# A change to a kernel

A Trainium2 kernel in raw Bass. Each change is traced through the code before it is run; then its result is given, and at the end why.

## The inputs

From the reference program:

~~~python
D_MODEL = 1024
BATCH = 1
SEQ = 1024
DEPTH = 1
CHUNK = 64
CONV_CH = D_MODEL // 2
CONV_WIDTH = 31
RET_HEADS = 8
RET_DV = (D_MODEL // 2) // RET_HEADS
RET_DK = RET_DV // 2
D_MIX = CONV_CH + RET_HEADS * RET_DV
N_MEM = 256
XATTN_HEADS = 4
XATTN_HEAD_DIM = D_MODEL // XATTN_HEADS
D_FF = 4 * D_MODEL
ROPE_BASE = 10000.0
EPS = 1e-6
IN_SPLITS = (CONV_CH, CONV_CH, RET_HEADS * RET_DK, RET_HEADS * RET_DK, RET_HEADS * RET_DV, RET_HEADS * RET_DV)
D_IN = sum(IN_SPLITS)
GRID_W = 64
CTX_LEN = 256
N_HEADS = 8
N_KV_HEADS = 2
HEAD_DIM = 64
GQA_GROUP = N_HEADS // N_KV_HEADS
ATT_WIDTH = N_HEADS * HEAD_DIM
KV_WIDTH = N_KV_HEADS * HEAD_DIM
CONV_WIDTH_2 = D_MODEL - ATT_WIDTH
CONV_GROUPS = 8
CONV_K = 3
WINDOW = 128
BLOCK = 128
ROPE_THETA = 10000.0
N_EXPERTS = 16
EC_CAPACITY_FACTOR = 2
D_EXPERT = 1024
IN_WIDTH = ATT_WIDTH + 2 * KV_WIDTH + 3 * CONV_WIDTH_2
_drawn_inputs = setup_inputs
def setup_inputs(seed=0):
    out = dict(first_inputs(seed))
    for name, value in second_inputs(seed + 1).items():
        if name != "x":
            out[name + "_2"] = value
    return out
def setup_inputs(seed=0):
    import zlib
    import numpy as np
    out = dict(_drawn_inputs(seed))
    spreads = {}
    factors = {'norm_mix_w': 2.868,
     'conv_b': 3.204,
     'conv_ln_w': 5.297,
     'conv_ln_b': 6.616,
     'ret_gn_w': 6.232,
     'norm_xattn_w': 8.0,
     'norm_mem_w': 8.0,
     'norm_mlp_w': 3.073,
     'ctx_2': 3.867,
     'b_ada_2': 4.615,
     'sink_2': 8.0,
     'g_ffn_2': 3.066}
    for name, (base, spread) in spreads.items():
        noise = np.random.default_rng([zlib.crc32(name.encode()), seed]).standard_normal(out[name].shape)
        drawn = base * np.exp(spread * noise) if base else spread * noise
        out[name] = __import__('jax').numpy.asarray(drawn.astype(out[name].dtype))
    for name, factor in factors.items():
        out[name] = (out[name] * factor).astype(out[name].dtype)
    return out
~~~

## The kernel

This version passes the check below. Parts that the changes do not touch are left out, as marked.

~~~python
from contextlib import ExitStack
import numpy as np
import concourse.bass as bass
from concourse import mybir
from concourse.alu_op_type import AluOpType as ALU
ACT = mybir.ActivationFunctionType
F32 = mybir.dt.float32
F32R = mybir.dt.float32r
BF16 = mybir.dt.bfloat16
I32 = mybir.dt.int32
U32 = mybir.dt.uint32
AX = mybir.AxisListType.X
P = 128
S = 1024
D = 1024
NT = S // P
# ... lines 17 to 20 left out
HR, DK, DV = 8, 32, 64
MEM = 256
XH, XD = 4, 256
# ... lines 24 to 32 left out
CI = 0
CO = CI + P
CF = CO + P
CM = CF + 16
CC2 = CM + 2 * P
# ... lines 38 to 49 stand in the diff
    c[:, CO:CO + P] = 1.0 / CC
    c[:, CF:CF + 16] = (10000.0 ** (-np.arange(16) / 16.0)).astype(np.float32)
    i = np.arange(P)
    c[:, CM:CM + P] = np.where(i[None, :] >= i[:, None], 0.0, BIG)
    c[:, CM + P:CM + 2 * P] = np.where(i[None, :] <= i[:, None], 0.0, BIG)
# ... lines 55 to 62 left out
    r = np.zeros((P, RPERS), np.float64)
    g = 1.0 - 2.0 ** (-5.0 - np.arange(HR))
    scale = DK ** -0.5
    for h in range(HR):
        m = g[h] ** np.abs(i[:, None] - i[None, :]) * ((i[:, None] // 64) <= (i[None, :] // 64))
        r[:, RM + h * P:RM + (h + 1) * P] = m * scale
        rows = slice(32 * (h % 4), 32 * (h % 4) + 32)
# ... lines 70 to 76 stand in the diff
          norm_xattn_w, norm_mem_w, xq_w, xkv_w, xo_w, norm_mlp_w, mlp_up_w, mlp_down_w, norm_f_w,
          c_2, ctx_2, c_ctx_2, w_ada_2, b_ada_2, g_mix_2, w_in_2, conv_w_2, sink_2, w_out_2, g_ffn_2,
          w_router_2, w_gate_2, w_up_2, w_down_2, g_final_2, consts, rconsts, out):
    mod_d = nc.dram_tensor("mod_rows", (2, 6 * D), F32, kind="Internal").ap()
# ... lines 81 to 84 left out
    K = 1024
    O_RAW, O_WH, O_WL = BASE, BASE + 16 * K, BASE + 32 * K
    O_AH, O_AL = BASE + 48 * K, BASE + 80 * K
    O_R = BASE + 112 * K
    O_S = O_R + 80 * K + 512
    O_T = O_S + 7 * K + 256
    def at(name, shape, dt, off):
        return nc.alloc_sbuf_tensor_at(name, shape, dt, offset=off)
# ... lines 93 to 106 left out
    VT = at("vectors_T", [P, 4, 37], F32, o); o += 608
# ... lines 108 to 119 left out
    YC = at("conv_out", [P, 4, S], F32, O_R + 16 * K + 512)
    QK = at("ret_qk", [P, NT, 512], F32, O_R + 32 * K + 512)
    V = at("ret_v", [P, NT, 512], F32, O_R + 48 * K + 512)
    G = at("ret_gate", [P, NT, 512], F32, O_R + 64 * K + 512)
    SQ = at("conv_squares", [P, 4, S], F32, O_R)
    CH = at("conv_hi", [P, 4, S], F32R, O_R + 16 * K + 512)
    CL = at("conv_lo", [P, 4, S], F32R, O_R)
# ... lines 127 to 129 left out
    CS1 = at("cos_sin", [P, 2, NT, 16], F32, o); o += 1024
    RT = at("rope_tmp", [P, 4, 256], F32, o); o += 4096
    o_state = o
    ANG = at("angle", [P, NT, 16], F32, o)
# ... lines 134 to 148 stand in the diff
    o = O_AL
    QKT = at("ret_qk_T", [P, 4, P], F32, o); o += 2048
    QBD = at("ret_q_heads", [P, 2, 4, P], F32, o); o += 4096
    QX = at("ret_q_decayed", [P, 2, 2, P], F32, o); o += 2048
    KZ = at("ret_k_decayed", [P, 2, 256], F32, o); o += 2048
    ST = at("ret_scores", [P, 8, P], F32, o); o += 4096
# ... lines 155 to 163 left out
    XM = at("x_max", [P, 16, 2], F32, O_R + 32 * K)
    XL = at("x_sum", [P, 16, 2], F32, O_R + 32 * K + 128)
    KX = at("x_k_T", [P, 8, MEM], F32, O_R + 32 * K + 512)
    VX = at("x_v", [P, 2, D], F32, O_R + 40 * K + 512)
    PX = at("x_probs", [P, 2, 512], F32, O_T)
# ... lines 169 to 226 left out
    BK = [PAIR[i // 2][:, 512 * (i % 2):512 * (i % 2 + 1)] for i in range(8)]
    with ExitStack() as stack:
        def sem(name):
            return stack.enter_context(nc.semaphore(name))
        w_raw = [sem("w_raw0"), sem("w_raw1")]
        w_hi, w_ready, w_used = sem("w_hi_made"), sem("w_ready"), sem("w_used")
        acc_ready, acc_act, acc_dve = sem("acc_ready"), sem("acc_free_act"), sem("acc_free_dve")
        nm_sd, nm_xn, nm_tp, nm_hi, nm_lo = (sem(s) for s in ("nm_sd", "nm_xn", "nm_tp", "nm_hi", "nm_lo"))
        nm_sq = sem("nm_sq")
        cst_in, x_in, vec_in, gain_in = sem("cst_in"), [sem(f"x_in{t}") for t in range(NT)], sem("vec_in"), sem("gain_in")
        dve_link, act_link, pool_link = sem("dve_link"), sem("act_link"), sem("pool_link")
        links = {"dve": 0, "act": 0, "pool": 0}
        def dlink(ins):
            links["dve"] += 1
            ins.then_inc(dve_link, 1)
            nc.vector.wait_ge(dve_link, links["dve"])
# ... lines 243 to 253 left out
        T_QK, T_V, T_G = plan(8, "d"), plan(8, "a"), plan(8, "a")
# ... lines 255 to 263 left out
        B_IN, B_WO, B_XQ, B_KV, B_XR, B_XO, B_ML = 0, 5, 7, 8, 12, 13, 15
# ... lines 265 to 267 left out
        for b_, n_ in ((B_IN, T_C + 8), (1, T_C + 16), (2, T_QK + 8), (3, T_V + 8), (4, T_G + 8), (B_WO, T_WO + 8),
                       (B_WO + 1, T_WO + 16), (B_KV, T_MK + 4), (B_KV + 1, T_MK + 8), (B_KV + 2, T_MV + 2),
# ... lines 270 to 282 left out
        def w_source(b, half):
            def cols(w, lo, n=512):
                return w[:, lo:lo + n].rearrange("(k p) n -> p k n", p=P)[:, 4 * half:4 * half + 4, :], n
            if b < 2:
                return [cols(w_in, CC * a + 256 * b, 256)[0] for a in range(2)], 512
            if b < B_WO:
                return cols(w_in, CC * b)
            if b < B_XQ:
                return cols(w_out, 512 * (b - B_WO))
# ... lines 292 to 300 left out
        def sp_load(b, half, src, width=512, when=None):
# ... lines 302 to 308 left out
        def split_hi(b, off=0, width=512):
            for j in range(4):
                half = j // 2
                if j % 2 == 0:
                    nc.scalar.wait_ge(w_raw[half], off * 16 + 16 * (b + 1) + 16 * min(b + 1, 2))
                if b >= 1 and j < 3:
                    nc.scalar.wait_ge(w_used, off * 3 + 3 * (b - 1) + j + 1)
                elif b >= 1:
                    nc.scalar.wait_ge(acc_ready, off * 12 + LAST[b - 1] + 1)
                nc.scalar.activation(WH[:, 2 * j:2 * j + 2, 0:width], raw[:, half, 2 * (j % 2):2 * (j % 2) + 2, 0:width],
                                     ACT.Copy).then_inc(w_hi, 1)
        def split_lo(b, off=0, width=512):
            for j in range(4):
                nc.vector.wait_ge(w_hi, off * 4 + 4 * b + j + 1)
                nc.vector.tensor_tensor(WL[:, 2 * j:2 * j + 2, 0:width],
                                        raw[:, j // 2, 2 * (j % 2):2 * (j % 2) + 2, 0:width],
                                        WH[:, 2 * j:2 * j + 2, 0:width], ALU.subtract).then_inc(w_ready, 1)
        def mm3(o_, lh, ll, rh, rl, start, stop):
            nc.tensor.matmul(o_, lh, rh, start=start, stop=False)
# ... lines 328 to 334 stand in the diff
            for t in range(lo, hi):
                n = n0 + t - lo
                if before:
                    before(t)
# ... lines 339 to 343 left out
                for k in range(8):
                    if t == lo and k % 2 == 0:
# ... lines 346 to 348 left out
                    if t == hi - 1 and k in (1, 3, 5):
# ... lines 350 to 353 left out
        def gemm_features(b, n0, before=None, after=None, off=0):
# ... lines 355 to 369 left out
        def norm_stats(i, src, junk=None):
            if i >= 2:
                nc.scalar.wait_ge(nm_tp, 2 * (i - 1))
            nc.scalar.activation(XN[:, i % 2, :] if junk is None else junk, src, ACT.Square,
                                 accum_out=SS[:, i:i + 1]).then_inc(nm_sq, 1)
            nc.scalar.wait_ge(nm_sq, i + 1)
            nc.scalar.activation(SD[:, i:i + 1], SS[:, i:i + 1], ACT.Sqrt, bias=EPSC[:, 0:1],
                                 scale=1.0 / D).then_inc(nm_sd, 1)
        def norm_rows(i, src, shift=None, gain=GAIN):
            nc.vector.wait_ge(nm_sd, i + 1)
            dlink(nc.vector.reciprocal(RS[:, i:i + 1], SD[:, i:i + 1]))
            r = nc.vector.scalar_tensor_tensor(out=XN[:, i % 2, :], in0=src, scalar=RS[:, i:i + 1], in1=gain[:, :],
                                               op0=ALU.mult, op1=ALU.mult)
            if shift is not None:
                dlink(r)
# ... lines 385 to 396 left out
        def norm_hi(i, dst):
            for hb in range(2):
                q = 2 * i + hb
                nc.scalar.wait_ge(nm_tp, q + 1)
                nc.scalar.activation(dst[:, 4 * hb:4 * hb + 4, :], BK[4 + q % 4][:, :].rearrange("p (c n) -> p c n", c=4),
                                     ACT.Copy).then_inc(nm_hi, 1)
        def norm_lo(i, hi, dst):
            for hb in range(2):
                q = 2 * i + hb
                nc.vector.wait_ge(nm_hi, q + 1)
                nc.vector.tensor_tensor(dst[:, 4 * hb:4 * hb + 4, :],
                                        BK[4 + q % 4][:, :].rearrange("p (c n) -> p c n", c=4),
                                        hi[:, 4 * hb:4 * hb + 4, :], ALU.subtract).then_inc(nm_lo, 1)
# ... lines 410 to 413 left out
        def plain_stats(j, src):
            if j >= 1:
                nc.scalar.wait_ge(pl_sd, j)
            nc.scalar.activation(JUNK[:, :], src, ACT.Square, accum_out=SS[:, 44 + j:45 + j]).then_inc(pl_sq, 1)
            nc.scalar.wait_ge(pl_sq, j + 1)
            nc.scalar.activation(SD[:, 44 + j:45 + j], SS[:, 44 + j:45 + j], ACT.Sqrt, bias=EPSC[:, 0:1],
                                 scale=1.0 / D).then_inc(pl_sd, 1)
        def plain_rows(j, rows):
            nc.vector.wait_ge(pl_sd, j + 1)
            dlink(nc.vector.reciprocal(RS[:, 44 + j:45 + j], SD[:, 44 + j:45 + j]))
            nc.vector.scalar_tensor_tensor(out=rows, in0=rows, scalar=RS[:, 44 + j:45 + j], in1=GF[:, :],
                                           op0=ALU.mult, op1=ALU.mult).then_inc(pl_x, 1)
        def residual_act(b, n0, ni, last=True):
            split_hi(b + 1)
            for t in range(NT):
                if t == 7 and last:
                    split_hi(b + 2)
# ... lines 431 to 435 left out
        def residual_dve(b, n0, ni, gain_count, loaded=None):
            for half in range(2):
                if half == 1:
                    nc.vector.wait_ge(gain_in, gain_count)
                for t in range(NT):
                    if t == 7:
                        split_lo(b + half + 1)
# ... lines 443 to 460 left out
        ada_in = [sem("ada_in0"), sem("ada_in1")]
        bias_in, mod_made, mod_out = sem("bias_in"), sem("mod_made"), [sem("mod_out0"), sem("mod_out1")]
        ada_n, ada_free, ada_acc = sem("ada_products"), sem("ada_piece_used"), sem("ada_acc")
        c_tp, c_silu = sem("c_transposed"), sem("c_silu")
        vt_sb = sem("vectors_ready")
        pad_done = sem("pad_done")
        trig = sem("trig_ready")
        conv_n = sem("conv_ops")
        ret_tp, ret_qx, ret_k, ret_kz = sem("ret_qk_T"), sem("ret_q_decayed"), sem("ret_k_copied"), sem("ret_kz")
        ret_s, ret_st, ret_y, ret_kv, ret_state = (sem(s) for s in ("ret_s", "ret_masked", "ret_y_sum", "ret_kv_sum", "ret_state_new"))
# ... lines 471 to 478 stand in the diff
            sem("xa_" + s) for s in ("scores", "max", "exp", "probs", "probs_T", "copied", "out", "hi", "lo"))
        u_sq, u_hi, u_lo = sem("hidden_squared"), sem("hidden_hi_made"), sem("hidden_lo_made")
        mod_in, gain_made = sem("mod_rows_in"), sem("gain_made")
        wr_in, gt2_in = sem("router_w_in"), sem("gate_row2_in")
        pl_sq, pl_sd, pl_x = sem("final_sum"), sem("final_rms"), sem("final_rows")
        x_saved = sem("x_saved")
        rt_tp, rt_cp, kz_zero = sem("rot_transposed"), sem("rot_copied"), sem("k_zeroed")
        u2_pad, c2_n, c2_hi, c2_lo = sem("short_conv_pad"), sem("short_conv_ops"), sem("short_conv_hi"), sem("short_conv_lo")
        at_s, at_m, at_e, at_t, at_c, at_o, at_on, at_ot, at_hi, at_lo = (
            sem("wa_" + s) for s in ("scores", "max", "exp", "probs_T", "copied", "out", "normed", "out_T", "hi", "lo"))
        h2_out, x3_out = [sem("h2_out0"), sem("h2_out1")], sem("x3_out")
        x3_new, rt_r, rt_m, rt_e, rt_a, rt_at, rt_ac = (
            sem("router_" + s) for s in ("x", "sum", "max", "exp", "aff", "aff_T", "aff_copied"))
        tk, tk_tp, tk_out = sem("topk"), sem("topk_T"), sem("topk_out")
        ew_in, ew_half = [sem(f"expert_w_in{i}") for i in range(6)], [sem(f"expert_w_half{i}") for i in range(3)]
        xs_in, y_out, y_free = sem("expert_rows_in"), sem("expert_out_stored"), sem("expert_out_free")
        ex_xl = sem("ex_rows_lo")
        W_SPLIT = 4 * (B_W2 + 2)
        ex_xt, ex_xc, ex_g, ex_sg, ex_u, ex_he, ex_ht, ex_hc, ex_d, ex_y, ex_gv = (
            sem("ex_" + s) for s in ("rows_T", "rows_copied", "gate", "silu", "up", "hidden", "hidden_T", "hidden_copied",
                                     "down", "out", "gate_col"))
        fin_out = sem("final_out")
        block = stack.enter_context(nc.Block())
        @block.sync
        def _(sp):
# ... lines 504 to 515 left out
            load_blocks(1, B_WO)
            load_blocks(B_WO, B_ML)
# ... lines 518 to 569 left out
        def _(pool):
# ... lines 571 to 580 left out
                pool.dma_start(POS[:, :], positions[0].rearrange("(t p) -> p t", p=P)).then_inc(vec_in, 16)
            row(SINK[:, :], sink_2[0], vec_in)
            for v in range(2):
                pool.dma_start(mod_d[v:v + 1, :], b_ada_2).then_inc(bias_in, 16)
# ... lines 585 to 592 stand in the diff
            row(GNW[:, :], ret_gn_w, ret_in)
# ... lines 594 to 605 stand in the diff
                    pool.wait_ge(ret_k, t + 2)
                    if t >= 2:
                        pool.wait_ge(ret_y, t)
                    pool.tensor_tensor(QX[:, (t + 1) % 2, :, :], QKT[:, 0:2, :],
# ... lines 610 to 622 stand in the diff
            row(GAIN[:, :], norm_mem_w, gain_in)
            pool.wait_ge(xa_lo, 16)
            row(GAIN[:, :], norm_mlp_w, gain_in)
            pool.wait_ge(nm_tp, 2 * N_B2)
# ... lines 627 to 711 left out
        def _(act):
            act.wait_ge(pad_done, 1)
            for t in range(NT):
# ... lines 715 to 718 left out
                if t == 4:
                    split_hi(0)
            norm_hi(N_MIX + 7, a_hi(7))
            act.wait_ge(c_tp, 1)
            act.activation(CS[:, :, :], BK[2][:, 0:16].rearrange("p (a k) -> p a k", a=2), ACT.Silu).then_inc(c_silu, 1)
            def sigmoid_half(i):
                c, part, h = CONV_ORDER[i]
                if part == "b":
                    act.wait_ge(acc_ready, T_C + i + 1)
                    act.activation(YC[:, c, h * 512:(h + 1) * 512], acc(T_C + i)[:, :], ACT.Sigmoid).then_inc(acc_act, 1)
            for i in range(7):
                sigmoid_half(i)
            split_hi(1)
# ... lines 732 to 735 left out
            split_hi(2)
            split_hi(3)
            for t in range(NT):
                if t == 7:
                    split_hi(4)
                act.wait_ge(acc_ready, T_V + t + 1)
                for h in range(HR):
                    c = slice(DV * h, DV * (h + 1))
                    i_ = act.activation(V[:, t, c], acc(T_V + t)[:, c], ACT.Copy, accum_out=VS[:, 0, h:h + 1])
                alink(i_)
                alink(act.activation(VS[:, 1, :], VS[:, 0, :], ACT.Copy, scale=-1.0 / DV))
                for h in range(HR):
                    c = slice(DV * h, DV * (h + 1))
                    i_ = act.activation(V[:, t, c], acc(T_V + t)[:, c], ACT.Identity, bias=VS[:, 1, h:h + 1])
                i_.then_inc(acc_act, 1)
            for t in range(NT):
                act.wait_ge(acc_ready, T_G + t + 1)
                act.activation(G[:, t, :], acc(T_G + t)[:, :], ACT.Silu).then_inc(acc_act, 1)
            def ret_copy(t):
                act.wait_ge(ret_tp, t + 1)
                if t >= 1:
                    act.wait_ge(ret_s, t)
                if t >= 2:
                    act.wait_ge(ret_qx, t - 1)
# ... lines 760 to 809 stand in the diff
            for m in range(2):
                norm_stats(N_MEM + m, MX[:, m, :])
            def query_copy(qb, m, n):
                h, c = m // 4, m % 4
                act.wait_ge(acc_ready, n + 1)
                act.activation(QT[:, 4 * qb + c, h * 512:(h + 1) * 512], acc(n), ACT.Copy).then_inc(acc_act, 1)
            for m in range(8):
                if m == 7:
                    split_hi(B_KV)
# ... lines 819 to 821 left out
            for kb in range(2):
                for c in range(4):
                    if c == 3:
                        split_hi(B_KV + kb + 1)
                    n = T_MK + 4 * kb + c
                    act.wait_ge(acc_ready, n + 1)
                    act.activation(KX[:, 4 * kb + c, :], acc(n)[:, 0:MEM], ACT.Copy).then_inc(acc_act, 1)
            for vb in range(2):
                for m in range(2):
                    if m == 1:
                        split_hi(B_KV + vb + 3)
                    n = T_MV + 2 * vb + m
                    act.wait_ge(acc_ready, n + 1)
                    act.activation(VX[:, m, 512 * vb:512 * (vb + 1)], acc(n), ACT.Copy).then_inc(acc_act, 1)
            for m in range(8):
                if m == 7:
                    split_hi(B_XO)
                query_copy(1, m, T_XR + m)
            for u in range(16 + 2):
                if u < 16:
# ... lines 842 to 844 left out
                    for h in range(2):
                        i_ = act.activation(PX[:, u % 2, 256 * h:256 * (h + 1)], BK[4 + u % 2][:, 256 * h:256 * (h + 1)], ACT.Exp,
                                            bias=XM[:, u, h:h + 1], scale=XD ** -0.5, accum_out=XL[:, u, h:h + 1])
                    i_.then_inc(xa_e, 1)
                if 1 <= u <= 16:
# ... lines 850 to 853 left out
                    act.activation(PT[:, w % 2, :, :], BK[6 + w % 2].rearrange("p (c n) -> p c n", c=4), ACT.Copy).then_inc(xa_pt, 1)
                if u >= 2:
# ... lines 856 to 858 left out
                    act.activation(AH[:, 4 * hp:4 * hp + 4, tok(t)], BK[w % 4].rearrange("p (c n) -> p c n", c=4),
                                   ACT.Copy).then_inc(xa_hi, 1)
            residual_act(B_XO, T_XO, N_MLP)
            def hidden_hi(m, f):
                h, c = m // 4, m % 4
                act.wait_ge(u_sq, f * 8 + m + 1)
                act.activation(UH[:, c, h * 512:(h + 1) * 512], UF[:, m % 2, :], ACT.Copy).then_inc(u_hi, 1)
            def mlp_block(f):
                for m in range(8):
                    if m == 7:
                        split_hi(B_ML + 1, off=2 * f)
# ... lines 870 to 875 left out
            def mod_copy(f, i, first=False):
# ... lines 877 to 879 left out
                act.activation(MODB[:, i, :], BK[6 + i][0:2, :], ACT.Copy).then_inc(mod_made, 1)
            def with_ada(f, first=False):
# ... lines 882 to 884 left out
                split_hi(B_ML + 2, off=2 * f)
            mlp_block(0)
            split_hi(B_ML + 2)
# ... lines 888 to 892 left out
            for t in range(NT + 2):
                if t < NT:
                    if t == NT - 1:
                        split_hi(B_I2)
# ... lines 897 to 908 left out
            def rot_copy(r):
                act.wait_ge(rt_tp, r + 1)
                ps = BK[4 + r % 4]
                if r < 8:
                    act.activation(QT2[:, :, tok(r)], ps.rearrange("p (c n) -> p c n", c=4), ACT.Copy).then_inc(rt_cp, 1)
                    return
                act.wait_ge(kz_zero, 2)
                i_ = tok(r - 8)
# ... lines 917 to 919 left out
                act.activation(KZ4[64:128, 1, i_], ps[64:128, P:2 * P], ACT.Copy).then_inc(rt_cp, 1)
# ... lines 921 to 928 left out
            for m in range(8):
# ... lines 930 to 935 left out
                act.activation(U2[:, c, 1 + h * 512:1 + (h + 1) * 512], acc(T_CG + m), ACT.Copy).then_inc(acc_act, 1)
# ... lines 937 to 939 left out
            for c in range(4):
                act.activation(AH[:, 4 + c, :], C2[:, c, :], ACT.Copy).then_inc(c2_hi, 1)
            for v in range(64 + 7):
                if v < 64:
# ... lines 944 to 950 left out
                    act.activation(ES2[:, v:v + 1], NM2[:, v:v + 1], ACT.Exp, bias=SINK[:, h:h + 1]).then_inc(at_e, 1)
                if v >= 6 and (v - 6) % 8 == 7:
                    t = (v - 6) // 8
                    act.wait_ge(at_ot, t + 1)
                    act.activation(AH[:, 0:4, tok(t)], BK[6 + t % 2].rearrange("p (c n) -> p c n", c=4), ACT.Copy).then_inc(at_hi, 1)
# ... lines 956 to 960 left out
            def router_copy(t):
                act.wait_ge(rt_at, t + 1)
                act.activation(AFT[:, tok(t)], BK[6 + t % 2][0:NE, P:2 * P], ACT.Copy).then_inc(rt_ac, 1)
            def h2_copy(t):
                for hb in range(2):
# ... lines 966 to 969 left out
                    act.activation(HTR[:, t % 2, 4 * hb:4 * hb + 4, :], BK[4 + q % 2].rearrange("p (c n) -> p c n", c=4),
                                   ACT.Copy).then_inc(nm_hi, 1)
# ... lines 972 to 985 left out
            def expert_w_hi(slot, e):
                act.wait_ge(ew_in[slot], 16 * e + 16)
                for j in range(2):
                    act.activation(EWH[slot][:, 2 * j:2 * j + 2, :], EW[slot][:, 2 * j:2 * j + 2, :], ACT.Copy).then_inc(w_hi, 1)
            def expert_rows_hi(e):
                act.wait_ge(ex_xt, e + 1)
                act.activation(XTH[:, :, :], PAIR[3][:, :].rearrange("p (c n) -> p c n", c=8), ACT.Copy).then_inc(ex_xc, 1)
# ... lines 993 to 1001 left out
            def expert_act(e, more=True, first=False):
# ... lines 1003 to 1005 left out
                act.activation(SG[:, :], PAIR[0][:, :], ACT.Silu).then_inc(ex_sg, 1)
# ... lines 1007 to 1013 left out
                act.activation(HTE[:, :, :], PAIR[3][:, :].rearrange("p (c n) -> p c n", c=8), ACT.Copy).then_inc(ex_hc, 1)
# ... lines 1015 to 1022 left out
        def _(dve):
# ... lines 1024 to 1034 left out
            dve.tensor_copy(VT[:, :, :], BK[3][:, 64:212].rearrange("p (c r) -> p c r", c=4)).then_inc(vt_sb, 1)
# ... lines 1036 to 1045 left out
            for n, (turn, back) in enumerate(((0.25, np.pi / 2), (0.0, 0.0))):
# ... lines 1047 to 1054 left out
                dlink(dve.tensor_scalar(a, a, float(back), None, ALU.add))
                dlink(dve.tensor_scalar(kk, a, float(1 / TWO_PI), MAGIC, ALU.mult, ALU.add))
                dlink(dve.tensor_scalar(kk, kk, MAGIC, None, ALU.subtract))
                dlink(dve.scalar_tensor_tensor(out=a, in0=kk, scalar=-TWO_PI, in1=a, op0=ALU.mult, op1=ALU.add))
                dlink(dve.tensor_scalar(a, a, 3.1415925, None, ALU.min))
                dlink(dve.tensor_scalar(a, a, -3.1415925, None, ALU.max))
            dve.tensor_copy(POSF[:, 0:1], POS[:, 0:1]).then_inc(trig, 1)
            dve.wait_ge(pad_done, 2)
            def gated_half(i):
                c, part, h = CONV_ORDER[i]
                if part == "a":
                    dve.wait_ge(acc_act, freed(T_C + i - 1)[1])
                    dve.wait_ge(acc_ready, T_C + i + 1)
                    dve.tensor_tensor(U[:, c, PADT + h * 512:PADT + (h + 1) * 512], acc(T_C + i)[:, :],
                                      YC[:, c, h * 512:(h + 1) * 512], ALU.mult).then_inc(acc_dve, 1)
            taps_done, last_tap, taps_n = [0] * 4, [0] * 4, [0, -1]
            def conv_taps(n, channels):
                for _ in range(n):
# ... lines 1073 to 1076 left out
                    w = VT[:, c, j:j + 1]
                    if j == 0:
                        i1 = max(i for i, (cc, part, h) in enumerate(CONV_ORDER) if cc == c and part == "a")
                        dve.wait_ge(acc_dve, freed(T_C + i1)[1])
                        i_ = dve.tensor_scalar(YC[:, c, :], src, w, VT[:, c, 31:32], ALU.mult, ALU.add)
                    else:
                        dve.wait_ge(conv_n, last_tap[c])
                        i_ = dve.scalar_tensor_tensor(out=YC[:, c, :], in0=src, scalar=w, in1=YC[:, c, :],
                                                      op0=ALU.mult, op1=ALU.add)
                    i_.then_inc(conv_n, 1)
# ... lines 1087 to 1090 left out
            def rope(t):
                dve.wait_ge(acc_ready, T_QK + t + 1)
                ps = acc(T_QK + t)[:, :].rearrange("p (h a f) -> p h a f", a=2, f=16)
                co = CS1[:, 0, t, :].unsqueeze(1).to_broadcast([P, 16, 16])
                si = CS1[:, 1, t, :].unsqueeze(1).to_broadcast([P, 16, 16])
# ... lines 1096 to 1101 left out
                dlink(dve.tensor_tensor(tmp[3], ps[:, :, 1, :], co, ALU.mult))
                q = QK[:, t, :].rearrange("p (h a f) -> p h a f", a=2, f=16)
                dve.tensor_tensor(q[:, :, 0, :], tmp[0], tmp[1], ALU.subtract)
# ... lines 1105 to 1108 left out
            split_lo(1)
# ... lines 1110 to 1117 left out
            split_lo(2)
            gated_half(15)
            dve.wait_ge(trig, 2)
            for t in range(NT):
                if t == 7:
                    split_lo(3)
# ... lines 1124 to 1127 left out
            split_lo(4)
            conv_taps(4 * TAPS - taps_n[0], [0, 1, 2, 3])
            dve.memset(STATE[:, :, :], 0.0).then_inc(ret_state, 1)
            dve.wait_ge(ret_in, 32)
# ... lines 1132 to 1137 left out
            def ret_mask(t):
# ... lines 1139 to 1141 left out
                for g in range(2):
                    i_ = dve.tensor_tensor(ST[:, 4 * g:4 * g + 4, :], BK[5 + g][:, :].rearrange("p (h n) -> p h n", h=4),
                                           RMK[:, 512 * g:512 * (g + 1)].rearrange("p (h n) -> p h n", h=4), ALU.mult)
                i_.then_inc(ret_st, 1)
            def ret_state_new(t):
                dve.wait_ge(ret_kv, t + 1)
                dlink(dve.tensor_tensor(TKV[:, :, :], BK[0][:, :].rearrange("p (g n) -> p g n", g=2),
                                        RC[:, 256:768].rearrange("p (g n) -> p g n", g=2), ALU.mult))
# ... lines 1150 to 1156 stand in the diff
                dve.wait_ge(ret_sq, t + 1)
                dve.tensor_reduce(YST[:, 1, :], YSQ[:, :].rearrange("p (h f) -> p h f", f=DV), AX, ALU.add).then_inc(ret_var, 1)
            def ret_scale(t):
                dve.wait_ge(ret_sd, t + 1)
                dlink(dve.reciprocal(YST[:, 3, :], YST[:, 2, :]))
                dve.wait_ge(ret_yg, t + 1)
                yd = YD[:, t % 2, :].rearrange("p (h f) -> p h f", f=DV)
                dve.tensor_tensor(yd, yd, YST[:, 3, :].unsqueeze(2).to_broadcast([P, 8, DV]), ALU.mult).then_inc(ret_yn, 1)
            def ret_c(t):
# ... lines 1166 to 1184 stand in the diff
                if t >= 1:
                    ret_var_sum(t - 1)
# ... lines 1187 to 1219 stand in the diff
            for m in range(2):
                norm_rows(N_MEM + m, MX[:, m, :])
            for m in range(2):
                norm_lo(N_MEM + m, MTH[:, :, tok(m)], MTL[:, :, tok(m)])
            for b in range(B_KV, B_XO + 1):
                split_lo(b)
            for u in range(16 + 3):
                if u < 16:
                    dve.wait_ge(xa_s, u + 1)
                    ps = BK[4 + u % 2].rearrange("p (h n) -> p h n", h=2)
                    dlink(dve.tensor_reduce(XM[:, u, :], ps, AX, ALU.max))
                    dve.tensor_scalar(XM[:, u, :], XM[:, u, :], -XD ** -0.5, None, ALU.mult).then_inc(xa_m, 1)
                if u >= 3:
# ... lines 1233 to 1235 left out
                    dve.tensor_tensor(AL[:, 4 * hp:4 * hp + 4, tok(t)], BK[w % 4].rearrange("p (c n) -> p c n", c=4),
                                      AH[:, 4 * hp:4 * hp + 4, tok(t)], ALU.subtract).then_inc(xa_lo, 1)
                if u < 16:
                    dve.wait_ge(xa_e, u + 1)
                    dlink(dve.reciprocal(XL[:, u, :], XL[:, u, :]))
                    for h in range(2):
                        pr = PX[:, u % 2, 256 * h:256 * (h + 1)]
                        i_ = dve.tensor_scalar(pr, pr, XL[:, u, h:h + 1], None, ALU.mult)
                    i_.then_inc(xa_p, 1)
            residual_dve(B_XO, T_XO, N_MLP, 64)
            ADA_AT = [1, 3, 5, 7]
            def hidden_lo(m, f):
                h, c = m // 4, m % 4
                dve.wait_ge(u_hi, f * 8 + m + 1)
                dve.tensor_tensor(UL[:, c, h * 512:(h + 1) * 512], UF[:, m % 2, :], UH[:, c, h * 512:(h + 1) * 512],
                                  ALU.subtract).then_inc(u_lo, 1)
            def ada_piece(f, i, both, first=False):
# ... lines 1253 to 1258 left out
                for k in (kk, kk + 1):
                    for v in vs:
# ... lines 1261 to 1263 left out
                        else:
                            dve.wait_ge(ada_n, done + (len(vs) * (k - 1) + v + 1))
                            ins = dve.scalar_tensor_tensor(out=sums, in0=w, scalar=CS[:, v, k:k + 1], in1=sums,
# ... lines 1267 to 1270 left out
            def mlp_block(f, after=None, both=None, first=False):
                for m in range(8):
                    if m == 7:
                        split_lo(B_ML + 1, off=2 * f)
# ... lines 1275 to 1281 left out
                for q in range(16):
                    if q == 15:
                        split_lo(B_ML + 2, off=2 * f)
# ... lines 1285 to 1369 left out
            for j in range(3):
                for c in range(4):
                    if j == 0:
                        i_ = dve.tensor_scalar(C2[:, c, :], U2[:, c, 0:S], VT[:, c, 34:35], None, ALU.mult)
                    else:
                        dve.wait_ge(c2_n, 4 * (j - 1) + c + 1)
                        i_ = dve.scalar_tensor_tensor(out=C2[:, c, :], in0=U2[:, c, j:j + S], scalar=VT[:, c, 34 + j:35 + j],
                                                      in1=C2[:, c, :], op0=ALU.mult, op1=ALU.add)
                    i_.then_inc(c2_n, 1)
# ... lines 1379 to 1386 left out
            for c in range(4):
                dve.wait_ge(c2_hi, c + 1)
                dve.tensor_tensor(AL[:, 4 + c, :], C2[:, c, :], AH[:, 4 + c, :], ALU.subtract).then_inc(c2_lo, 1)
            for v in range(64 + 7):
# ... lines 1391 to 1404 left out
                if v >= 4 and (v - 4) % 8 == 7:
# ... lines 1406 to 1413 left out
                    dve.tensor_tensor(OT[:, :].rearrange("p (h f) -> p h f", f=AD), BK[6 + t % 2].rearrange("p (h f) -> p h f", f=AD),
                                      ls.unsqueeze(2).to_broadcast([P, 8, AD]), ALU.mult).then_inc(at_on, 1)
                if v >= 6 and (v - 6) % 8 == 7:
                    t = (v - 6) // 8
                    dve.wait_ge(at_hi, t + 1)
                    dve.tensor_tensor(AL[:, 0:4, tok(t)], BK[6 + t % 2].rearrange("p (c n) -> p c n", c=4), AH[:, 0:4, tok(t)],
                                      ALU.subtract).then_inc(at_lo, 1)
# ... lines 1421 to 1434 left out
            for half in range(2):
                for t in range(NT + (4 if half else 0)):
                    if t < NT:
# ... lines 1438 to 1446 left out
                        i_ = dve.tensor_tensor(xs, xs, tmp, ALU.add)
                        if half == 1:
                            i_.then_inc(x3_new, 1)
# ... lines 1450 to 1486 left out
            def expert_w_lo(slot, e):
                for j in range(2):
                    c = slice(2 * j, 2 * j + 2)
                    dve.wait_ge(w_hi, 8 * e + (W_SPLIT + 2 * slot + j + 1))
                    dve.tensor_tensor(EWL[slot][:, c, :], EW[slot][:, c, :], EWH[slot][:, c, :], ALU.subtract).then_inc(w_ready, 1)
            def expert_rows_lo(e):
                dve.wait_ge(ex_xc, e + 1)
                dve.tensor_tensor(XTL[:, :, :], PAIR[3][:, :].rearrange("p (c n) -> p c n", c=8), XTH[:, :, :],
                                  ALU.subtract).then_inc(ex_xl, 1)
# ... lines 1496 to 1519 left out
        def _(pe):
# ... lines 1521 to 1553 left out
            def ret_T(t):
                if t == 0:
                    pe.wait_ge(acc_dve, freed(T_QK + 7)[1])
                else:
                    pe.wait_ge(ret_k, t)
                for n in range(4):
                    m = pe.transpose(BK[4][:, n * P:(n + 1) * P], QK[:, t, n * P:(n + 1) * P], IDN)
                m.then_inc(ret_tp, 1)
            def ret_scores(t):
                pe.wait_ge(ret_k, t + 1)
                if t >= 1:
                    pe.wait_ge(ret_st, t)
                for g in range(2):
                    m = pe.matmul(BK[5 + g][:, :], QKT[:, 2 + g, :], QBD[:, g, :, :].rearrange("p h n -> p (h n)"), start=True, stop=True)
                m.then_inc(ret_s, 1)
            def ret_keys(t):
                pe.wait_ge(ret_kz, t + 1)
                if t >= 1:
                    pe.wait_ge(ret_state, t + 1)
                for g in range(2):
                    m = pe.matmul(BK[0][:, 256 * g:256 * (g + 1)], KZ[:, t % 2, g * P:(g + 1) * P], V[:, t, 256 * g:256 * (g + 1)],
                                  start=(g == 0), stop=(g == 1), skip_group_check=True)
                m.then_inc(ret_kv, 1)
            def ret_sum(t):
                if t >= 1:
# ... lines 1579 to 1582 left out
                    for g in range(2):
                        pe.matmul(BK[7][:, 256 * g:256 * (g + 1)], QX[:, t % 2, g, :], STATE[:, g, :], start=(g == 0), stop=False,
                                  skip_group_check=True)
                pe.wait_ge(ret_st, t + 1)
                for h in range(HR):
                    m = pe.matmul(BK[7][:, DV * h:DV * (h + 1)], ST[:, h, :], V[:, t, DV * h:DV * (h + 1)],
                                  start=(t == 0 and h == 0), stop=(h == HR - 1), skip_group_check=True)
                m.then_inc(ret_y, 1)
            def ret_back(t):
                pe.wait_ge(ret_yn, t + 1)
                if t >= 1:
                    pe.wait_ge(ret_lo, t)
                for n in range(4):
                    m = pe.transpose(back_bank(t)[:, n * P:(n + 1) * P], YD[:, t % 2, n * P:(n + 1) * P], IDN)
                m.then_inc(ret_ty, 1)
            def ln_mean_sum(h):
                pe.wait_ge(conv_n, 4 * TAPS)
                for c in range(4):
# ... lines 1601 to 1608 stand in the diff
            gemm_tokens(4, T_G, after=lambda t: ret_T(0) if t == 6 else None)
# ... lines 1610 to 1628 stand in the diff
                def lo(k):
# ... lines 1630 to 1636 stand in the diff
                if m == 0:
                    pe.wait_ge(nm_lo, 2 * (N_XAT + 4))
                if m == 4:
                    pe.wait_ge(nm_lo, 2 * (N_XAT + 8))
            gemm_features(B_XQ, T_XQ, before=first_queries, after=lambda m: norm_transpose(N_XAT + 7 + m) if m < 3 else None)
# ... lines 1642 to 1657 left out
            for vb in range(2):
                gemm_tokens(B_KV + 2 + vb, T_MV + 2 * vb, hi=2, lhs=mem_lhs)
# ... lines 1660 to 1927 left out
~~~

## The check

Each version is built for the chip and then run in the instruction-level simulator with its race detector on. The run must end, and the outputs must be finite and agree with the reference within bounds. A version can fail by a data race, a semaphore race, a deadlock, NaN or inf, wrong values, a read of memory that it has not written, or a refusal by the build. The simulator fills memory that was never written with NaN and refuses most reads of bytes that still belong to an earlier tile. The race detector takes semaphore waits and drains, with what follows from them, as order. Queue order serves between TensorE's matmuls and transposes, except in the row-tile case below; on another engine it does not order a compute instruction's write after an earlier compute instruction's read, whatever the distance. It also counts as data races, when nothing orders them, two engines on one PSUM bank and 32-partition quadrant, reads included; two matmuls from different row tiles of one tiling mode into one bank and quadrant; and two Pool instructions in which different Q7 cores both read or both write the same 16 partitions, the cores being counted from each operand's start partition. A wait on an engine's compute instruction covers its earlier compute instructions. Most reads of SBUF or PSUM bytes last written under another tensor's name are refused, padding included.

## Change 1, to the kernel above

~~~diff
--- before.py
+++ after.py
@@ -38,12 +38,12 @@
 CSEL = CC2 + 2 * NT * 32
 CPERS = CSEL + 8
 RM = 0
-RZ = RM + HR * P
-RG = RZ + HR
+RG = RM + HR * P
 RQ = RG + 2
 RX = RQ + 4
 RB = RX + 2 * P
-RPERS = RB + 2 * 4 * DV
+RZ = RB + 2 * 4 * DV
+RPERS = RZ + HR * DK
 def shape_constants():
     c = np.zeros((P, CPERS), np.float32)
     c[:, CI:CI + P] = np.eye(P)
@@ -70,7 +70,7 @@
         r[rows, RX + (h // 4) * P:RX + (h // 4 + 1) * P] = scale * g[h] ** (i + 1.0)
         r[rows, RB + h * DV:RB + (h + 1) * DV] = 1.0
         r[rows, RQ + h % 4] = 1.0
-        r[:, RZ + h] = g[h] ** (P - 1.0 - i)
+        r[:, RZ + DK * h:RZ + DK * (h + 1)] = (g[h] ** (P - 1.0 - i))[:, None]
         r[rows, RG + h // 4] = g[h] ** P
     return c, r.astype(np.float32)
 def build(nc, x, mem, positions, norm_mix_w, w_in, conv_w, conv_b, conv_ln_w, conv_ln_b, ret_gn_w, w_out,
@@ -134,15 +134,15 @@
     ANK = at("angle_turns", [P, 2, NT, 16], F32, o + 512)
     RMK = at("ret_mask", [P, HR * P], F32, O_T + 1088)
     STATE = at("ret_state", [P, 2, 256], F32, o_state)
-    RZG = at("ret_zeta", [P, HR + 6], F32, o_state + 2048)
+    RGQ = at("ret_columns", [P, 6], F32, o_state + 2048)
     VS = at("ret_v_mean", [P, 2, 8], F32, o_state + 2048 + 64)
+    YST = at("ret_stats", [P, 4, 8], F32, o_state + 2048 + 128)
     VEC = at("vector_rows", [37, 512], F32, O_T + 1088)
     C8 = at("c_rows", [16, P], F32, O_T + 32 * 2 + 512)
     o = O_AH
     RC = at("ret_consts", [P, RPERS - RX], F32, o); o += (RPERS - RX) * 4
     GNW = at("ret_gn_row", [P, 512], F32, o); o += 2048
     YSQ = at("ret_squares", [P, 512], F32, o); o += 2048
-    YST = at("ret_stats", [P, 4, 8], F32, o); o += 128
     SDL = at("conv_ln_rstd", [P, S], F32, o); o += 4096
     YD = at("ret_y", [P, 2, 512], F32, o); o += 4096
     assert o <= O_AH + 16 * K
@@ -328,7 +328,7 @@
             nc.tensor.matmul(o_, lh, rl, start=False, stop=False)
             return nc.tensor.matmul(o_, ll, rh, start=False, stop=stop)
         def back_bank(t):
-            return BK[1] if t < NT - 1 else BK[5]
+            return BK[1] if t < 6 else BK[t - 1]
         def tok(t):
             return slice(t * P, (t + 1) * P)
         def gemm_tokens(b, n0, lo=0, hi=NT, before=None, after=None, lhs=None, rhs_cols=(0, 512), lhs_k=None):
@@ -471,8 +471,8 @@
         ret_yg, ret_sq, ret_var, ret_sd, ret_yn, ret_ty, ret_hi, ret_lo = (
             sem(s) for s in ("ret_y_gated", "ret_sq", "ret_var", "ret_sd", "ret_yn", "ret_ty", "ret_hi", "ret_lo"))
         ret_gg, ret_in = sem("ret_gate_gained"), sem("ret_consts_in")
-        ln_mean, ln_d, ln_sq, ln_var, ln_sd, ln_yn, ln_silu, ln_hi, ln_lo = (
-            sem("ln_" + s) for s in ("mean", "d", "sq", "var", "sd", "yn", "silu", "hi", "lo"))
+        ln_mean, ln_d, ln_sq, ln_var, ln_sd, ln_rstd, ln_yn, ln_silu, ln_hi, ln_lo = (
+            sem("ln_" + s) for s in ("mean", "d", "sq", "var", "sd", "rstd", "yn", "silu", "hi", "lo"))
         x2_in = [sem(f"x_again{t}") for t in range(NT)]
         rows_in = sem("mem_and_ctx_rows_in")
         xa_s, xa_m, xa_e, xa_p, xa_t, xa_pt, xa_o, xa_hi, xa_lo = (
@@ -585,8 +585,8 @@
             pool.memset(EPSC[:, :], EPS).then_inc(pad_done, 1)
             pool.memset(U[:, :, 0:PADT], 0.0).then_inc(pad_done, 1)
             pool.wait_ge(acc_dve, freed(T_QK + 7)[1])
-            pool.dma_start(RMK[:, :], rconsts[:, 0:RZ]).then_inc(ret_in, 16)
-            pool.dma_start(RZG[:, :], rconsts[:, RZ:RX]).then_inc(ret_in, 16)
+            pool.dma_start(RMK[:, :], rconsts[:, 0:RG]).then_inc(ret_in, 16)
+            pool.dma_start(RGQ[:, :], rconsts[:, RG:RX]).then_inc(ret_in, 16)
             pool.wait_ge(ret_in, 32)
             pool.wait_ge(acc_ready, T_G + 8)
             pool.dma_start(RC[:, :], rconsts[:, RX:RPERS]).then_inc(ret_in, 16)
@@ -594,12 +594,16 @@
             def k_decayed(t):
                 if t >= 2:
                     pool.wait_ge(ret_kv, t - 1)
-                pool.tensor_tensor(KZ[:, t % 2, :].rearrange("p (h f) -> p h f", f=DK),
-                                   QK[:, t, 256:512].rearrange("p (h f) -> p h f", f=DK),
-                                   RZG[:, 0:8].unsqueeze(2).to_broadcast([P, 8, DK]), ALU.mult).then_inc(ret_kz, 1)
+                pool.tensor_tensor(KZ[:, t % 2, :], QK[:, t, 256:512], RC[:, 768:1024], ALU.mult).then_inc(ret_kz, 1)
+            def ln_scale(h):
+                pool.wait_ge(ln_rstd, h + 1)
+                for c in range(4):
+                    y = YC[:, c, 512 * h:512 * (h + 1)]
+                    i_ = pool.tensor_tensor(y, y, SDL[:, 512 * h:512 * (h + 1)], ALU.mult)
+                i_.then_inc(ln_yn, 1)
+            pool.wait_ge(ret_in, 64)
             k_decayed(0)
             k_decayed(1)
-            pool.wait_ge(ret_in, 64)
             for t in range(NT):
                 pool.tensor_tensor(G[:, t, :], G[:, t, :], GNW[:, :], ALU.mult).then_inc(ret_gg, 1)
                 if t + 1 < NT:
@@ -610,13 +614,16 @@
                                        RC[:, 0:256].rearrange("p (g n) -> p g n", g=2), ALU.mult).then_inc(ret_qx, 1)
                 if t + 2 < NT - 1:
                     k_decayed(t + 2)
+                if t in (4, 5):
+                    ln_scale(t - 4)
             pool.wait_ge(ret_yg, 8)
             pool.wait_ge(ret_y, 8)
             for t in range(NT):
                 pool.dma_start(X[:, t, :], x[0, tok(t), :]).then_inc(x2_in[t], 16)
-            pool.wait_ge(ln_yn, 4)
+            pool.wait_ge(ln_yn, 2)
             row(GAIN[:, :], norm_xattn_w, gain_in)
-            pool.wait_ge(ln_lo, 4)
+            pool.wait_ge(ln_lo, 2)
+            pool.wait_ge(ret_lo, 8)
             for m in range(2):
                 pool.dma_start(MX[:, m, :], mem[0, tok(m), :]).then_inc(rows_in, 16)
             pool.wait_ge(nm_xn, N_MEM)
@@ -760,50 +767,47 @@
                 act.activation(QKT[:, :, :], BK[4][:, :].rearrange("p (g n) -> p g n", g=4), ACT.Copy)
                 for g in range(2):
                     for r in range(4):
-                        i_ = act.activation(QBD[:, g, r, :], BK[4][:, g * P:(g + 1) * P], ACT.Copy, scale=RZG[:, 10 + r:11 + r])
+                        i_ = act.activation(QBD[:, g, r, :], BK[4][:, g * P:(g + 1) * P], ACT.Copy, scale=RGQ[:, 2 + r:3 + r])
                 i_.then_inc(ret_k, 1)
             def ret_hi_copy(t):
                 act.wait_ge(ret_ty, t + 1)
                 act.activation(AH[:, 4:8, tok(t)], back_bank(t)[:, :].rearrange("p (c n) -> p c n", c=4), ACT.Copy).then_inc(ret_hi, 1)
-            def ln_square(c):
-                act.wait_ge(ln_d, 2 * c + 2)
-                act.activation(SQ[:, c, :], YC[:, c, :], ACT.Square).then_inc(ln_sq, 1)
+            def half(tile, h):
+                return tile[:, :, 512 * h:512 * (h + 1)]
+            def ln_square(h):
+                act.wait_ge(ln_d, h + 1)
+                act.activation(half(SQ, h), half(YC, h), ACT.Square).then_inc(ln_sq, 1)
             def ln_sqrt(h):
                 act.wait_ge(ln_var, h + 1)
                 act.activation(SDL[:, h * 512:(h + 1) * 512], BK[2 + h][:, :], ACT.Sqrt, bias=EPSC[:, 0:1]).then_inc(ln_sd, 1)
-            def ln_out(c):
-                act.wait_ge(ln_yn, c + 1)
-                act.activation(SQ[:, c, :], YC[:, c, :], ACT.Silu, scale=VT[:, c, 32:33], bias=VT[:, c, 33:34]).then_inc(ln_silu, 1)
-                act.wait_ge(ln_silu, c + 1)
-                act.activation(CH[:, c, :], SQ[:, c, :], ACT.Copy).then_inc(ln_hi, 1)
+            def ln_out(h):
+                act.wait_ge(ln_yn, h + 1)
+                for c in range(4):
+                    i_ = act.activation(SQ[:, c, 512 * h:512 * (h + 1)], YC[:, c, 512 * h:512 * (h + 1)], ACT.Silu,
+                                        scale=VT[:, c, 32:33], bias=VT[:, c, 33:34])
+                i_.then_inc(ln_silu, 1)
+                act.wait_ge(ln_silu, h + 1)
+                act.activation(half(CH, h), half(SQ, h), ACT.Copy).then_inc(ln_hi, 1)
             act.wait_ge(ret_in, 32)
             ret_copy(0)
             for t in range(NT):
+                if t >= 2:
+                    ret_hi_copy(t - 2)
                 if t + 1 < NT:
                     ret_copy(t + 1)
+                if t == 0:
+                    split_hi(B_WO)
                 act.wait_ge(ret_y, t + 1)
                 act.activation(YSQ[:, :], BK[7][:, :], ACT.Square).then_inc(ret_sq, 1)
-                if t == 1:
-                    ln_square(0)
-                    ln_square(1)
-                if t == 2:
-                    ln_square(2)
-                    ln_square(3)
-                if t == 4:
-                    ln_sqrt(0)
-                    ln_sqrt(1)
-                if t == 5:
-                    split_hi(B_WO)
-                if t == 6:
-                    ln_out(0)
-                    ln_out(1)
-                if t == 7:
-                    ln_out(2)
-                    ln_out(3)
+                if t in (1, 2):
+                    ln_square(t - 1)
+                if t in (5, 6):
+                    ln_out(t - 5)
                 act.wait_ge(ret_var, t + 1)
                 act.activation(YST[:, 2, :], YST[:, 1, :], ACT.Sqrt, bias=EPSC[:, 0:1], scale=1.0 / DV).then_inc(ret_sd, 1)
-                if t >= 1:
-                    ret_hi_copy(t - 1)
+                if t in (3, 4):
+                    ln_sqrt(t - 3)
+            ret_hi_copy(6)
             ret_hi_copy(7)
             residual_act(B_WO, T_WO, N_XAT)
             act.wait_ge(rows_in, 32)
@@ -1150,7 +1154,7 @@
                 if t >= 1:
                     dve.wait_ge(ret_y, t + 1)
                 for g in range(2):
-                    i_ = dve.scalar_tensor_tensor(out=STATE[:, g, :], in0=STATE[:, g, :], scalar=RZG[:, 8 + g:9 + g],
+                    i_ = dve.scalar_tensor_tensor(out=STATE[:, g, :], in0=STATE[:, g, :], scalar=RGQ[:, g:g + 1],
                                                   in1=TKV[:, g, :], op0=ALU.mult, op1=ALU.add)
                 i_.then_inc(ret_state, 1)
             def ret_var_sum(t):
@@ -1166,19 +1170,18 @@
                 dve.wait_ge(ret_hi, t + 1)
                 dve.tensor_tensor(AL[:, 4:8, tok(t)], back_bank(t)[:, :].rearrange("p (c n) -> p c n", c=4),
                                   AH[:, 4:8, tok(t)], ALU.subtract).then_inc(ret_lo, 1)
-            def ln_center(c):
-                for h in range(2):
-                    dve.wait_ge(ln_mean, h + 1)
-                    y = YC[:, c, h * 512:(h + 1) * 512]
-                    dve.tensor_tensor(y, y, BK[2 + h][:, :], ALU.subtract).then_inc(ln_d, 1)
+            def half(tile, h):
+                return tile[:, :, 512 * h:512 * (h + 1)]
+            def ln_center(h):
+                dve.wait_ge(ln_mean, h + 1)
+                dve.tensor_tensor(half(YC, h), half(YC, h), BK[2 + h][:, :].unsqueeze(1).to_broadcast([P, 4, 512]),
+                                  ALU.subtract).then_inc(ln_d, 1)
             def ln_recip(h):
                 dve.wait_ge(ln_sd, h + 1)
-                return dve.reciprocal(SDL[:, h * 512:(h + 1) * 512], SDL[:, h * 512:(h + 1) * 512])
-            def ln_scale(c):
-                dve.tensor_tensor(YC[:, c, :], YC[:, c, :], SDL[:, :], ALU.mult).then_inc(ln_yn, 1)
-            def ln_low(c):
-                dve.wait_ge(ln_hi, c + 1)
-                dve.tensor_tensor(CL[:, c, :], SQ[:, c, :], CH[:, c, :], ALU.subtract).then_inc(ln_lo, 1)
+                dve.reciprocal(SDL[:, h * 512:(h + 1) * 512], SDL[:, h * 512:(h + 1) * 512]).then_inc(ln_rstd, 1)
+            def ln_low(h):
+                dve.wait_ge(ln_hi, h + 1)
+                dve.tensor_tensor(half(CL, h), half(SQ, h), half(CH, h), ALU.subtract).then_inc(ln_lo, 1)
             dve.wait_ge(ret_in, 64)
             for t in range(NT):
                 ret_mask(t)
@@ -1187,33 +1190,20 @@
                     ret_scale(t - 1)
                 if t + 1 < NT:
                     ret_state_new(t)
+                if t == 0:
+                    split_lo(B_WO)
                 ret_gate(t)
                 if t >= 2:
                     ret_c(t - 2)
-                if t == 1:
-                    ln_center(0)
-                    ln_center(1)
-                if t == 2:
-                    ln_center(2)
-                    ln_center(3)
-                    dve.wait_ge(ln_d, 8)
-                if t == 5:
-                    ln_recip(0)
-                    dlink(ln_recip(1))
-                    ln_scale(0)
-                    ln_scale(1)
-                if t == 6:
-                    ln_scale(2)
-                    ln_scale(3)
-                    split_lo(B_WO)
-                if t == 7:
-                    ln_low(0)
-                    ln_low(1)
+                if t in (0, 1):
+                    ln_center(t)
+                if t in (4, 5):
+                    ln_recip(t - 4)
+                if t in (6, 7):
+                    ln_low(t - 6)
             ret_var_sum(7)
             ret_scale(7)
             ret_c(6)
-            ln_low(2)
-            ln_low(3)
             ret_c(7)
             residual_dve(B_WO, T_WO, N_XAT, 32, x2_in)
             dve.wait_ge(gain_in, 48)
@@ -1601,8 +1591,8 @@
                     m = pe.matmul(BK[2 + h][:, :], ONESM, YC[:, c, h * 512:(h + 1) * 512], start=(c == 0), stop=(c == 3))
                 m.then_inc(ln_mean, 1)
             def ln_var_sum(h):
-                pe.wait_ge(ln_d, 8)
-                pe.wait_ge(ln_sq, 4)
+                pe.wait_ge(ln_d, h + 1)
+                pe.wait_ge(ln_sq, h + 1)
                 for c in range(4):
                     m = pe.matmul(BK[2 + h][:, :], ONESM, SQ[:, c, h * 512:(h + 1) * 512], start=(c == 0), stop=(c == 3))
                 m.then_inc(ln_var, 1)
@@ -1610,19 +1600,22 @@
             pe.wait_ge(acc_act, freed(T_G + 7)[1])
             for t in range(NT):
                 ret_scores(t)
+                if t >= 2:
+                    ret_back(t - 2)
+                if t == 0:
+                    ret_T(1)
+                    ln_mean_sum(0)
                 if t + 1 < NT:
                     ret_keys(t)
-                if t + 1 < NT:
+                if 1 <= t < NT - 1:
                     ret_T(t + 1)
                 if t == 0:
-                    ln_mean_sum(0)
                     ln_mean_sum(1)
                 ret_sum(t)
-                if t in (3, 4):
-                    ln_var_sum(t - 3)
-                if t >= 1:
-                    ret_back(t - 1)
-            pe.wait_ge(ln_lo, 4)
+                if t in (2, 3):
+                    ln_var_sum(t - 2)
+            pe.wait_ge(ret_st, 8)
+            ret_back(6)
             def mixed_lhs(t):
                 def hi(k):
                     return (CH if k < 4 else AH)[:, k, tok(t)]
@@ -1630,7 +1623,8 @@
                     return (CL if k < 4 else AL)[:, k, tok(t)]
                 return hi, lo
             def before_mixed(t):
-                pe.wait_ge(ret_lo, t + 1 if t != 1 else 7)
+                pe.wait_ge(ret_lo, t + 1 if t != 1 else 6)
+                pe.wait_ge(ln_lo, t // 4 + 1)
             gemm_tokens(B_WO, T_WO, lhs_k=mixed_lhs, before=before_mixed, after=lambda t: ret_back(7) if t == 0 else None)
             gemm_tokens(B_WO + 1, T_WO + 8, lhs_k=mixed_lhs, after=lambda t: norm_transpose(N_XAT + t - 1) if t >= 1 else None)
             def first_queries(m):
~~~

### Trace

1. Hunks in diff order.
- `RZ` moves last and widens to HR*DK. The fill writes DK columns per head.
- Tiles: `RZG` [P,14] becomes `RGQ` [P,6]; `YST` moves from `O_AH` to `o_state+2176`.
- `back_bank`: BK[1] for t<6, BK[5] for 6, BK[6] for 7.
- Semaphore `ln_rstd` is added.
- Pool: DMA ranges change, `k_decayed` reads `RC[:,768:1024]` after `ret_in` 64, `ln_scale` is added at t=4,5, and the later waits change.
- Act: layer norm goes by column halves, `split_hi(B_WO)` runs at t=0, `ret_hi_copy(t-2)` opens the trip.
- DVE: `RGQ` scalar, halved `ln_*`, `split_lo(B_WO)` at t=0.
- PE: `ln_var_sum` waits, loop order, `ret_back(t-2)`, and `before_mixed` with `ret_lo` 6 and `ln_lo` t//4+1.

2. Constants. RG=1024, RQ=1026, RX=1030, RB=1286, RZ=1798, RPERS=2054. `RC` holds 1024 floats: 0:256 is RX, 256:768 is RB, 768:1024 is RZ. `RGQ` gets columns 1024..1029, so `RGQ[:, g:g+1]` is RG and `RGQ[:, 2+r:3+r]` is RQ. `RMK` takes 1024 columns. Each matches its tile. Head h fills DK columns at 32h, the layout of `QK[:, t, 256:512]`.

3. Space in `O_AH`: 4096+2048+2048+4096+4096 = 16384, so `assert o <= O_AH + 16 * K` holds with equality. `AH[:, 4:8]` starts at +16 KiB and stays clear. `VS` is 64 bytes at +2112 and ends at +2176, where `YST` starts; `YST` ends at +2304. `ANG` and `ANK` end by +1536. The printed lines show no later overlap; growth is 128 bytes, and BASE is left out, so no total can be formed.

4. Pool's constants. Two DMAs, wait 32, then RC and GNW, then wait 64: each threshold needs every DMA issued so far, so no partial count can satisfy it. RC and KZ lie over the gemm operands, and both follow `pool.wait_ge(acc_ready, T_G + 8)`. Both operands of `k_decayed` are fp32 in SBUF, legal on Pool.

5. Start of the loops. PE t=0: scores(0) needs `ret_k` 1. ret_T(1) needs `ret_k` 1 and refills BK[4] after Act read it. ln_mean_sum(0) needs `conv_n` 4*TAPS. keys(0) needs `ret_kz` 1. Act t=0: ret_copy(1) needs `ret_tp` 2 and `ret_s` 1, both given; then split_hi(5) needs `w_used` 13..15 and the last T_G matmul, already done. DVE t=0: mask, state_new(0) on `ret_kv` 1, split_lo(5) on `w_hi`, gate(0) on the first sum, ln_center(0) on `ln_mean` 1. Act then waits `ret_var` 1, which DVE trip 1 gives after mask(1). That needs scores(1) with `ret_k` 2 and `ret_st` 1. No cycle. The SP waits for B_WO are partly left out; the calls to `split_hi` and `split_lo` keep their block order.

6. Middle: does the lag of two close a circle? PE t=2: scores(2), then back(0) on `ret_yn` 1 from DVE trip 1. Act trip 2 begins with ret_hi_copy(0) on `ret_ty` 1. DVE ret_c(0) follows in trip 2 on `ret_hi` 1. PE back(1) at t=3 needs `ret_lo` 1. All resolve. YD: gate(2) overwrites slot 0 read by back(0). It follows sum(2), which DVE state_new(2) waits through `ret_y` 3, and back(0) precedes sum(2) on PE, so the wait covers it.

7. Layer norm ordering. Half 0: `ln_mean` 1, center at DVE t=0, `ln_d` 1, Act square at t=1, `ln_sq` 1, PE ln_var_sum(0) at t=2, `ln_var` 1, Act ln_sqrt(0) at the end of t=3, `ln_sd` 1, DVE recip at t=4, `ln_rstd` 1, Pool scale at t=4, `ln_yn` 1, Act ln_out(0) at t=5, `ln_hi` 1, DVE ln_low(0) at t=6. Half 1 is one trip later everywhere, ending at DVE t=7. PE reads of `YC` half 0 finish before centering by `ln_mean`; half 1 uses other columns. DVE's read of its own conv result is ordered by `ln_mean`, since PE waited on all of `conv_n`.

8. Can Pool's blocking `ln_scale` stall its suppliers? At Pool t=4, `ret_gg` 5, `ret_qx` 5 and k_decayed(6) are issued before the wait. DVE's recip(0) needs gate(4), with `ret_gg` 5, and sum(4), which needs QX of tile 4 made in Pool trip 3. At t=5, `ret_gg` 6 and `ret_qx` 6 precede the wait for `ln_rstd` 2; Act's ret_copy(6) precedes ln_out(0) and gives `ret_k` 7. recip(1) needs `ln_sd` 2 from Act t=4. Act ln_out(1) at t=6 comes after ret_copy(7), which needs `ret_qx` 6. No circle.

9. Aliases: `CH` covers `YC`, and `CL` covers `SQ`. Could half 0 of CH spoil a later YC read? Columns 0:512 and 512:1024 are disjoint in every channel, and each access takes one half. The Silu write over SQ half 0 follows PE's variance read by `ln_yn` from `ln_rstd` from `ln_sd` from `ln_var`. The CH write follows its own Silu reads by `ln_silu` h+1. The CL write follows Act's SQ read by `ln_hi`. SQ over `conv_in`-era bytes: DVE's taps precede `ln_d`. Pool's four multiplies are covered by the increment on the last one. The Trainium skill's GPSIMD page warns that Pool instructions do not order different cores; here every core keeps its own partitions and each instruction its own channel.

10. Banks. back(6) writes BK[5] after `pe.wait_ge(ret_st, 8)`, so mask(7) has read BK[5] and BK[6]. back(7) in BK[6] waits `ret_yn` 8. BK[1] last holds back(5), released by `ret_lo` 6, which is what `before_mixed(1)` waits for. The mapping of acc to banks is left out; if it uses BK[0..3], BK[2] and BK[3] need Act's ln_sqrt reads finished. `ln_lo` 1 is issued on DVE after ln_recip(1), which waited `ln_sd` 2, so both are covered even though only half 0 is awaited. BK[0]'s last reader is state_new(6), before DVE's trip-7 work and so before `ret_lo` 6; it also precedes `ln_lo` 1 on DVE.

11. Tail. Tile 0 of the output gemm needs `ret_lo` 1 and `ln_lo` 1. back(7) after it needs `ret_lo` 7, given by DVE ret_c(6) after the loop: back(6) to `ret_ty` 7, to ret_hi_copy(6). ret_c(7) then gives `ret_lo` 8, needed by gemm tile 7. Tiles 4..7 wait `ln_lo` 2. Pool's wait on `ret_lo` 8 stands after the X and GAIN DMAs, so residual_dve is not starved. SDL bytes are reused only after the gemm, whose `ln_lo` 2 descends from `ln_yn` 2.

12. New operand shapes: centering reads one PSUM operand, `BK[2+h]` broadcast over four channels, and one in SBUF. The Trainium skill's PSUM page allows VectorE one PSUM tensor input. `YST` is written by DVE and Act under its own name before each read, and scale(t) on `ret_sd` orders the next overwrite.

13. Weighing. No fault is met. The riskiest access is the early use of BK[3] after waiting only for `ln_lo` 1; it closes on `dve.wait_ge(ln_sd, h + 1)` in ln_recip(1), before ln_low(0). What remains is unseen placement beside `YST` and the unseen bank plan. The forecast is a pass.

Verdict before the run: it passes the check (chance of passing: 84 in 100).

### Result

The version passed the check. It also gave the right result on a Trainium2 chip.

## Why change 1 passed

A near version failed with a data race:

~~~text
RaceCondition: Single-core race (core 0)
READ(ret_columns_85) without proper synchronization with prior op WRITE(ret_columns_85) that updates ret_consts_in to 32, but this READ only waited on ret_consts_in >= 0. The prior op is SDMA packets on SWDGE queue 0 (qPoolDynamic) engines 0,1,2,3,4,5,6,7,8,9,10,11,12,13,14,15 (#13 on engine 0).
Prior Instruction I-408 :  PL DMACopy out=[dt.float32@ret_columns_85_set:[[6, 128], [1, 6]]] in=[dt.float32@in_rconsts_set+1024:[[2054, 128], [1, 6]]] queue=qPoolDynamic mode=Copy oob_is_err=True cce_op=AluOpType.bypass single_packet=False ant_dge_precooked=False  update:S[ret_consts_in]+=16
[cut]
~~~

From that version to this one:

~~~diff
--- before.py
+++ after.py
@@ -624,4 +624,5 @@
             row(GAIN[:, :], norm_xattn_w, gain_in)
             pool.wait_ge(ln_lo, 2)
+            pool.wait_ge(ret_lo, 8)
             for m in range(2):
                 pool.dma_start(MX[:, m, :], mem[0, tok(m), :]).then_inc(rows_in, 16)
@@ -788,4 +789,5 @@
                 act.wait_ge(ln_silu, h + 1)
                 act.activation(half(CH, h), half(SQ, h), ACT.Copy).then_inc(ln_hi, 1)
+            act.wait_ge(ret_in, 32)
             ret_copy(0)
             for t in range(NT):
~~~

Act's first use of the small constant tile is the easiest place to break. `ret_copy(0)` reads `RGQ[:, 2 + r:3 + r]` as the scale of four activations per group. Those bytes come from a Pool DMA, `pool.dma_start(RGQ[:, :], rconsts[:, RG:RX]).then_inc(ret_in, 16)`.

The waits inside `ret_copy(0)` do not reach that DMA. With t = 0 it waits only on `ret_tp` 1, and PE gives that after `acc_dve`, which is also what Pool waits on before it starts the load. The transpose and the load can therefore run side by side. Pool's own `pool.wait_ge(ret_in, 32)` holds Pool alone, and DVE has its own wait.

`act.wait_ge(ret_in, 32)` before `ret_copy(0)` closes this. The count is exact: two DMAs give 16 each, and Pool starts the next two only after its own wait for 32.

The near version lacks that line. It also lacks `pool.wait_ge(ret_lo, 8)`, which stands after the loads of this tile and cannot order its first read. Its message names the write I-408, six columns at offset 1024 of rows of 2054, which is `RG:RX`, and a READ of `ret_columns` that waited on `ret_consts_in >= 0`. The reader is not named in the part shown. The printed code has two readers of this tile: DVE's in `ret_state_new`, which comes after `dve.wait_ge(ret_in, 64)`, and Act's `QBD` activation, so a READ that waited on 0 is Act's. The deciding rule comes from the message, and the Trainium skill's DMA page agrees: only the full increment means that the data has landed.

The trace in hindsight. The forecast was right, but no step decided the real risk. Step 4 checks `ret_in` for Pool only, and step 2 matches `RGQ` columns without asking how Act is ordered after the load. Step 12 asks who writes before the first read for `YST`, not for `RGQ`.

Step 7 is false in "half 1 is one trip later everywhere": `ln_mean_sum(0)` and `ln_mean_sum(1)` both run in PE trip 0. The later stages are one trip apart.

Step 11, "reused only after the gemm", rests on left-out lines (`a_hi`); `norm_transpose` already runs within the second gemm. Step 10's bank plan and step 3's space beside `YST` also rested on unseen lines. The pass settles these doubts for the simulator, and the right result on the chip shows no harm there.

To carry over. When a constant tile filled by another queue's DMA is renamed or repacked, check for each engine that reads it that its own waits before the first read reach the DMA's full count; a wait on the issuing engine alone does not serve the others.
